# A change to a kernel

A Trainium2 kernel in raw Bass. Each change is traced through the code before it is run; then its result is given, and at the end why.

## The inputs

From the reference program:

~~~python
D_MODEL = 2048
BATCH = 1
SEQ = 256
DEPTH = 4
N_MIXERS = 4
N_SSD = (DEPTH + 3) // 4
N_FOX = (DEPTH + 2) // 4
N_MLA = (DEPTH + 1) // 4
N_S5 = DEPTH // 4
ALPHA = (2.0 * DEPTH) ** 0.25
BETA = (8.0 * DEPTH) ** -0.25
LN_EPS = 1e-5
RMS_EPS = 1e-6
Q_BLOCK = 128
SSD_EXPAND = 2
SSD_D_INNER = SSD_EXPAND * D_MODEL
SSD_HEADDIM = 64
SSD_HEADS = SSD_D_INNER // SSD_HEADDIM
SSD_GROUPS = 8
SSD_STATE = 128
SSD_CONV = 4
SSD_CHUNK = 128
SSD_CONV_DIM = SSD_D_INNER + 2 * SSD_GROUPS * SSD_STATE
SSD_IN_DIM = SSD_D_INNER + SSD_CONV_DIM + SSD_HEADS
DT_PROJ_SCALE = 0.1
FOX_HEADS = 16
FOX_HEAD_DIM = D_MODEL // FOX_HEADS
FOX_WIDTH = FOX_HEADS * FOX_HEAD_DIM
FOX_IN_DIM = 4 * FOX_WIDTH + FOX_HEADS
FGATE_PROJ_SCALE = 0.1
MLA_HEADS = 16
MLA_Q_RANK = 512
MLA_KV_RANK = 512
MLA_NOPE = 128
MLA_ROPE = 64
MLA_V = 128
MLA_WIDTH = MLA_HEADS * MLA_V
MLA_IN_DIM = MLA_Q_RANK + MLA_KV_RANK + MLA_ROPE + MLA_WIDTH
ROPE_BASE = 10000.0
S5_WIDTH = D_MODEL
S5_GROUP = 16
def setup_inputs(seed=0):
    out = dict(first_inputs(seed))
    for name, value in second_inputs(seed + 1).items():
        if name != "x":
            out[name + "_2"] = value
    return out
def setup_inputs(seed=0):
    import zlib
    import numpy as np
    out = dict(_drawn_inputs(seed))
    spreads = {}
    factors = {'ssd_conv_b': 5.59,
     'ssd_norm_w': 8.0,
     'mla_q_norm': 8.0,
     'mla_kv_norm': 8.0,
     's5_lambda_re': 64.0,
     's5_lambda_im': 64.0,
     's5_log_step': 64.0,
     's5_b_re': 64.0,
     's5_b_im': 64.0,
     's5_c_re': 64.0,
     's5_c_im': 64.0,
     's5_d': 6.666,
     's5_w_glu': 2.892,
     's5_b_glu': 8.0,
     'g_mix_2': 3.149,
     'diff_lambda_2': 4.531,
     'diff_subln_2': 5.566,
     'g_cross_2': 8.0,
     'g_mem_2': 8.0,
     'g_ffn_2': 4.094,
     'conv_b_2': 28.654,
     'g_final_2': 7.703}
    for name, (base, spread) in spreads.items():
        noise = np.random.default_rng([zlib.crc32(name.encode()), seed]).standard_normal(out[name].shape)
        drawn = base * np.exp(spread * noise) if base else spread * noise
        out[name] = jnp.asarray(drawn.astype(out[name].dtype))
    for name, factor in factors.items():
        out[name] = (out[name] * factor).astype(out[name].dtype)
    return out
~~~

## The kernel

This version passes the check below. Parts that the changes do not touch are left out, as marked.

~~~python
from contextlib import ExitStack
import numpy as np
import concourse.bass as bass
from concourse import mybir
F32 = mybir.dt.float32
F32R = mybir.dt.float32r
I32 = mybir.dt.int32
ACT = mybir.ActivationFunctionType
ALU = mybir.AluOpType
AX = mybir.AxisListType
P = 128
T = 256
TT = T // P
D = 2048
KC = D // P
N = 512
# ... lines 17 to 21 left out
LN_EPS, RMS_EPS = 1e-5, 1e-6
# ... lines 23 to 32 left out
CKV_SLOT = S5_SLOT + 64
# ... lines 34 to 37 left out
def weight_stream(w):
# ... lines 39 to 50 left out
    def columns(m, *ranges, rows=D):
        for r in range(0, rows, 4 * P):
            put(*[(m, r, 4, c, n) for c, n in ranges])
    def rows(m, r, k):
        for c in range(0, D, N):
# ... lines 56 to 73 left out
    for b in range(5):
        for h in range(4 * b, min(4 * b + 4, FOX_HEADS)):
            columns(w["fox_w_in"], *[(i * D + h * P, P) for i in range(4)])
            if h == 0:
                narrow(w["fox_w_in"][:, 4 * D:])
# ... lines 79 to 119 left out
    for r in range(0, D, 4 * P):
# ... lines 121 to 181 left out
    add = np.zeros((16, 512), np.float32)
# ... lines 183 to 186 left out
def arrays(w):
    w = {k: np.asarray(v) for k, v in w.items()}
    one = {k: v[0] if v.ndim > 1 and v.shape[0] == 1 else v for k, v in w.items()}
    def cols(m):
        return np.ascontiguousarray(m.reshape(-1, P).T)
    con, hot, add = shape_constants()
    taps = np.concatenate([one["ssd_conv_w"], one["ssd_conv_b"][None]]).reshape(5, 48, P).transpose(2, 0, 1)
    ff = np.concatenate([one["conv_w_2"], one["conv_b_2"][None]]).reshape(4, 44, P).transpose(2, 0, 1)
    return {
# ... lines 196 to 211 left out
        "s5_b": np.stack([one[k].reshape(64, P, 16).transpose(1, 0, 2).reshape(P, 1024)
                          for k in ("s5_b_re", "s5_b_im")], 1).reshape(P, D),
        "s5_c": np.stack([one[k].transpose(0, 2, 1).reshape(64, P, 16).transpose(1, 0, 2).reshape(P, 1024)
                          for k in ("s5_c_re", "s5_c_im")], 1).reshape(P, D),
# ... lines 216 to 236 left out
def wait(engine, sem, at, k=0):
# ... lines 238 to 261 left out
def program(nc, a, keep):
    def sb(name, shape, dt=F32, within=keep):
        return within.enter_context(nc.sbuf_tensor(name, shape, dt))
    def sem(name):
        return keep.enter_context(nc.semaphore(name))
    acc = sb("acc", [P, TT, D])
# ... lines 268 to 272 left out
    gain = sb("gain", [P, D])
    offs = sb("offs", [P, D])
# ... lines 275 to 284 left out
    mstats = sb("mstats", [P, TT, 4, 6])
    mv = sb("mv", [P, TT, 2])
    powin = sb("powin", [P, 4])
# ... lines 288 to 296 left out
    with ExitStack() as s:
        src = sb("src", [P, TT, D], within=s)
# ... lines 299 to 326 left out
    with ExitStack() as s:
        nat = sb("nat", [P, 2, TT, N], within=s)
# ... lines 329 to 333 left out
        probT = sb("probT", [P, 512], within=s)
# ... lines 335 to 367 left out
        with ExitStack() as s2:
            toep = sb("toep", [P, 16, 384], within=s2)
            with ExitStack() as s3:
                rows2 = sb("rows2", [P, D], within=s3)
                rhot = sb("rhot", [48, N], within=s3)
                rvec = sb("rvec", [MIX_HEADS, N], within=s3)
                rtab = sb("rtab", [48, 16], within=s3)
            memk = sb("memk", [P, MEM_HEADS, T], within=s2)
            memv = small[:, :, :].rearrange("p (t c) n -> p t (c n)", t=TT)
            toep_row = toep[:, :, :].rearrange("p h t -> p (h t)")
            cprob = toep_row[:, 0:D].rearrange("p (h q k) -> p h q k", h=MEM_HEADS, q=TT)
            cprobT = toep_row[:, D:2 * D].rearrange("p (h n) -> p h n", h=MEM_HEADS)
            cmax = sb("cmax", [P, MEM_HEADS, TT], within=s2)
            csum = sb("csum", [P, MEM_HEADS, TT], within=s2)
            lrow = sb("lrow", [P, 4, 64], within=s2)
            lprod = sb("lprod", [P, 2, 64], within=s2)
            lam = sb("lam", [P, 4], within=s2)
            subg = sb("subg", [P, 1], within=s2)
            knat = sb("knat", [P, TT, N], within=s2)
    memory = (offs, rows2)
    with ExitStack() as s:
        uy5 = sb("uy5", [P, KC + 1, T], within=s)
        z5 = sb("z5", [P, KC, T], within=s)
        bs5 = sb("bs5", [P, 2, 4, 4, 32], within=s)
        cs5 = sb("cs5", [P, 2, 4, 5, 32], within=s)
        wb5 = sb("wb5", [P, 2, 4, P], within=s)
        bg5 = sb("bg5", [P, KC], within=s)
        halfpi = sb("halfpi", [P, 16], within=s)
        pows5 = sb("pows5", [P, 2, 5, 2, 64], within=s)
        w5 = sb("w5", [P, 4, T], within=s)
        trig5 = sb("trig5", [P, 2, T], within=s)
        co5 = sb("co5", [P, 2, 64], within=s)
        d5 = sb("d5", [P, 64], within=s)
        spare = small[:, :, :].rearrange("p c n -> p (c n)")
        par5 = spare[:, 0:192].rearrange("p (a t) -> p a t", a=3)
        tmp5 = spare[:, 192:704].rearrange("p (a t) -> p a t", a=8)
        q5 = bs5[:, :, :, :, :].rearrange("p x j s i -> p (x j) (s i)").rearrange("p (k b) t -> p k (b t)", b=2)
        tz5 = cs5[:, :, :, :, :].rearrange("p x j n i -> p (x j n i)")[:, 0:4 * T].rearrange("p (k t) -> p k t", k=4)
        b5 = gain[:, :].rearrange("p (c t i) -> p c t i", c=2, i=16)
        c5 = offs[:, :].rearrange("p (c t i) -> p c t i", c=2, i=16)
        q4 = small[:, :, :].rearrange("p c n -> p (c n)").rearrange("p (a t) -> p a t", a=4)
    with ExitStack() as s:
        natg = sb("natg", [P, TT, N], within=s)
        natu = sb("natu", [P, TT, N], within=s)
        gc = sb("gc", [P, 4, T], within=s)
        tg = sb("tg", [P, 4, T], within=s)
        hh = sb("hh", [P, 4, T], within=s)
        fw = sb("fw", [P, 4, 44], within=s)
        fwg = sb("fwg", [P, 4, 4], within=s)
    banks = keep.enter_context(nc.psum_tensor("banks", [P, 8, N], F32))
    bank = [banks[:, i, :] for i in range(8)]
    pairs = [(bank[0], bank[1]), (bank[2], bank[3])]
    COPIES = 32
    acs_dram = nc.dram_tensor("acs_scratch", [SSD_HEADS, T], F32, kind="Internal").ap()
    cum_dram = nc.dram_tensor("cum_scratch", [FOX_HEADS, T], F32, kind="Internal").ap()
    turns_dram = nc.dram_tensor("turns_scratch", [16, P, T], F32, kind="Internal").ap()
    rvec_dram = nc.dram_tensor("rvec_scratch", [COPIES, MIX_HEADS, N], F32, kind="Internal").ap()
    raw_loaded = [sem(f"raw_loaded{i}") for i in range(RAWS)]
    hi_ready = sem("hi_ready")
    lo_ready = sem("lo_ready")
    slots_used = sem("slots_used")
    free = [sem("pair0_free"), sem("pair1_free")]
    params_loaded = sem("params_loaded")
    ident_loaded = sem("ident_loaded")
    x_loaded = [sem(f"x_loaded{tt}") for tt in range(TT)]
    norm_loaded = sem("norm_loaded")
    src_ready = sem("src_ready")
    xt_done = sem("xt_done")
# ... lines 436 to 441 stand in the diff
    act_done = sem("act_done")
    pe_asked = sem("pe_asked")
    kpeT_done = sem("kpeT_done")
    nat_ready = sem("nat_ready")
    head_nat = sem("head_nat")
    lat_done = sem("lat_done")
    lath_ready = sem("lath_ready")
    latl_ready = sem("latl_ready")
    dt_asked = sem("dt_asked")
    dt_exp = sem("dt_exp")
    dt_rows = sem("dt_rows")
    dt_turned = sem("dt_turned")
    dt_ready = sem("dt_ready")
    gate_rows = sem("gate_rows")
    cum_done = sem("cum_done")
    cum_stored = sem("cum_stored")
    cumk_loaded = sem("cumk_loaded")
    kpe_rows = sem("kpe_rows")
    kpe_turned = sem("kpe_turned")
    out_stored = sem("out_stored")
    turned = sem("turned")
    conv_ready = sem("conv_ready")
    tanh_ready = sem("tanh_ready")
    x_silu = sem("x_silu")
    back_done = sem("back_done")
    bnat_ready = sem("bnat_ready")
    xdt_ready = sem("xdt_ready")
    cb_done = sem("cb_done")
    cb_ready = sem("cb_ready")
    acs_stored = sem("acs_stored")
    arow_loaded = sem("arow_loaded")
    seg_ready = sem("seg_ready")
    decay_ready = sem("decay_ready")
    m_ready = sem("m_ready")
    ydiag_done = sem("ydiag_done")
    y_read = sem("y_read")
    state_done = sem("state_done")
    state_ready = sem("state_ready")
    yoff_done = sem("yoff_done")
    gated = sem("gated")
    squared = sem("squared")
    normed = sem("normed")
    yt_done = sem("yt_done")
    yh_ready = sem("yh_ready")
    yl_ready = sem("yl_ready")
    qkT_done = sem("qkT_done")
    qkT_ready = sem("qkT_ready")
    scores_done = sem("scores_done")
    logits_ready = sem("logits_ready")
    probs_ready = sem("probs_ready")
    mixed_ready = sem("mixed_ready")
    probT_done = sem("probT_done")
    probT_ready = sem("probT_ready")
    pv_done = sem("pv_done")
    head_ready = sem("head_ready")
    headT_done = sem("headT_done")
    headh_ready = sem("headh_ready")
    headl_ready = sem("headl_ready")
    rope_ready = sem("rope_ready")
    rvec_ready = sem("rvec_ready")
    rvec_stored = sem("rvec_stored")
    toep_loaded = sem("toep_loaded")
    par_loaded = sem("par_loaded")
    step_ready = sem("step_ready")
    theta_ready = sem("theta_ready")
    sines_ready = sem("sines_ready")
    norm5_ready = sem("norm5_ready")
    s5_loaded = sem("s5_loaded")
# ... lines 510 to 589 left out
    def first_lows(pool, slot, r):
        pool.wait_ge(src_ready, 4 * (r - 1) + 2)
        for n in range(slot, slot + (1 if slot == S5_SLOT else 2)):
# ... lines 593 to 607 left out
        wl = WL[:, place, 0:chunks * width].rearrange("p (k n) -> p k n", k=chunks)
        lo, hi = cols or (0, width)
        for k in only or range(chunks):
            for tt in tts:
                out = pairs[pair][tt][:, lo:hi]
                at = slice(tt * P, tt * P + P)
                start, stop = first and k == 0, last and k == chunks - 1
                nc.tensor.matmul(out, xh[:, k0 + k, at], wh[:, k, lo:hi], start=start, stop=False)
                nc.tensor.matmul(out, xh[:, k0 + k, at], wl[:, k, lo:hi], start=False, stop=False)
                ins = nc.tensor.matmul(out, xl[:, k0 + k, at], wh[:, k, lo:hi], start=False, stop=stop)
        if done:
            ins.then_inc(slots_used, 1)
    def products_across(pe, n, pair, s, ks=range(4)):
        wait(pe, lo_ready, n, 1)
        place = n.first % PARTS
        wh = WH[:, place, :].rearrange("p (k n) -> p k n", k=4)
        wl = WL[:, place, :].rearrange("p (k n) -> p k n", k=4)
        for k in ks:
            for c in range(4):
                out = banks[:, 2 * pair + c // 2, (c % 2) * T:(c % 2) * T + T]
                at = slice(c * P, c * P + P)
                start, stop = s == 0 and k == 0 and c % 2 == 0, s == 3 and k == 3 and c % 2 == 1
                nc.tensor.matmul(out, wh[:, k, at], XH[:, 4 * s + k, :], start=start, stop=False)
                nc.tensor.matmul(out, wl[:, k, at], XH[:, 4 * s + k, :], start=False, stop=False)
                ins = nc.tensor.matmul(out, wh[:, k, at], XL[:, 4 * s + k, :], start=False, stop=stop)
        if ks[-1] == 3:
            ins.then_inc(slots_used, 1)
    def out_products_of(pe, claims, n, c, pair, chunks=4, first=0):
        wait(pe, free[pair], claims.claim(pair))
        products(pe, n.plus(c), chunks, N, pair, True, True, YH, YL, k0=first)
    def begin_half(pe, claims, slot, chunks, begun, c, upto):
        if begun[c] == 0 and c % 2 == 0:
            wait(pe, free[c // 2], claims.claim(c // 2))
        half_products(pe, At(slot + c), chunks, bank[c][:, :], 0, range(begun[c], upto))
        begun[c] = upto
    def last_products(pe, claims, slot, i, source, chunks=4, begun=(0, 0, 0, 0)):
        for tt in range(TT):
            for c in range(4):
                if c % 2 == 0 and (tt or not begun[c]):
                    wait(pe, free[c // 2], claims.claim(c // 2))
                rest = range(0 if tt else begun[c], chunks)
                half_products(pe, At(slot + c), chunks, bank[c][:, :], tt, rest).then_inc(slots_used if tt else half_done, 1)
                if tt == 1 and c == 2 and i is not None:
                    turn_groups(pe, i, source, 0, 2)
        if i is not None:
            turn_groups(pe, i, source, 2, 4)
    def half_products(pe, n, chunks, out, tt, ks):
        wait(pe, lo_ready, n, 1)
        place = n.first % PARTS
        wh = WH[:, place, 0:chunks * N].rearrange("p (k n) -> p k n", k=chunks)
        wl = WL[:, place, 0:chunks * N].rearrange("p (k n) -> p k n", k=chunks)
        at = slice(tt * P, tt * P + P)
        for k in ks:
            nc.tensor.matmul(out, YH[:, k, at], wh[:, k, :], start=k == 0, stop=False)
            nc.tensor.matmul(out, YH[:, k, at], wl[:, k, :], start=False, stop=False)
            ins = nc.tensor.matmul(out, YL[:, k, at], wh[:, k, :], start=False, stop=k == chunks - 1)
        return ins
    def first_products(pe, claims, n, width, pair, i, source):
        wait(pe, free[pair], claims.claim(pair))
        for s in range(2):
            pe.wait_ge(xl_ready, 8 * i + s + 1)
            products(pe, n.plus(s), 4, width, pair, s == 0, False, k0=4 * s, tts=(0,), done=False)
        turn_groups(pe, i, source, 4, 6)
        for s in range(2):
            pe.wait_ge(xl_ready, 8 * i + 4 + s + 1)
            products(pe, n.plus(s), 4, width, pair, s == 0, False, k0=4 * s, tts=(1,))
            turn_groups(pe, i, source, 6 + s, 7 + s)
        pe.wait_ge(xl_ready, 8 * i + 7)
# ... lines 676 to 682 stand in the diff
        else:
            dve.wait_ge(slots_used, slot + c + 1)
        at = acc[:, tt, c * N:c * N + N]
# ... lines 686 to 693 stand in the diff
        for tt in range(TT):
            at = acc[:, tt, c * N:c * N + N]
            ins = nc.vector.tensor_tensor(at, at, pairs[pair][tt][:, :], ALU.add)
        ins.then_inc(free[pair], 1)
    def evacuate(act, dst, pair, n, width=N):
        wait(act, slots_used, n, 1)
        for tt in range(TT):
            ins = nc.scalar.activation(dst[:, tt, 0:width], pairs[pair][tt][:, 0:width], ACT.Copy)
        ins.then_inc(free[pair], 1)
    asked = {"act": 0, "pe": 0, "pow": 0}
    served_pe, served_act, served_pool = [0], [0], [0]
    def ask(kind):
        asked[kind] += 1
        return asked[kind]
    def narrow_products(pe, n, out):
        wait(pe, lo_ready, n, 1)
        place = n.first % PARTS
        wh = WH[:, place, :].rearrange("p (k n) -> p k n", k=KC)
        wl = WL[:, place, :].rearrange("p (k n) -> p k n", k=KC)
        for k in range(KC):
            nc.tensor.matmul(out, wh[:, k, :], XH[:, k, :], start=k == 0, stop=False)
            nc.tensor.matmul(out, wl[:, k, :], XH[:, k, :], start=False, stop=False)
            ins = nc.tensor.matmul(out, wh[:, k, :], XL[:, k, :], start=False, stop=k == KC - 1)
        ins.then_inc(slots_used, 1)
    def turn_groups(pe, i, source, lo, hi):
        for q in range(lo, hi):
            tt, c = q // 4, 4 * (q % 4)
            if i == 0:
                pe.wait_ge(x_loaded[tt], 16)
                pe.wait_ge(ident_loaded, 16)
            else:
                pe.wait_ge(src_ready, 4 * turn_after[i] + 2 * tt + c // 8 + 1)
            wait(pe, xl_ready, 8 * i + q - 3)
            for k in range(4):
                ins = nc.tensor.transpose(bank[4 + q % 4][:, k * P:k * P + P],
                                          rows_of(source, tt, slice((c + k) * P, (c + k + 1) * P)), ident)
            ins.then_inc(xt_done, 1)
    def turn_high(act, i, lo=0, hi=8):
        for q in range(lo, hi):
            tt, c = q // 4, 4 * (q % 4)
            if i == 5:
                act.wait_ge(slots_used, CKV_SLOT + 2 * (q % 4) + 2)
            act.wait_ge(xt_done, 8 * i + q + 1)
            nc.scalar.activation(XH[:, c:c + 4, tt * P:tt * P + P],
                                 bank[4 + q % 4][:, :].rearrange("p (k t) -> p k t", k=4), ACT.Copy).then_inc(xh_ready, 1)
    def turn_low(dve, i, lo=0, hi=8):
        for q in range(lo, hi):
            tt, c = q // 4, 4 * (q % 4)
            dve.wait_ge(xh_ready, 8 * i + q + 1)
            at = (slice(None), slice(c, c + 4), slice(tt * P, tt * P + P))
            nc.vector.tensor_tensor(XL[at], bank[4 + q % 4][:, :].rearrange("p (k t) -> p k t", k=4),
                                    XH[at].bitcast(F32), ALU.subtract).then_inc(xl_ready, 1)
    def scale_residual(dve):
        for tt in range(TT):
            nc.vector.tensor_scalar(acc[:, tt, :], acc[:, tt, :], ALPHA, None, ALU.mult)
        dve.drain()
    turn_after = {0: 0, 1: 0, 2: 1, 3: 2, 4: 3, 5: 5, 6: 6, 7: 7}
    HALVES = [(tt, slice(h * D // 2, (h + 1) * D // 2)) for tt in range(TT) for h in range(2)]
    def statistics(dve, source, c):
# ... lines 753 to 769 stand in the diff
            dve.wait_ge(lo_ready, slot + 3 + LEAD)
            split_low(dve, At(slot + 3 + LEAD))
# ... lines 772 to 783 stand in the diff
        split_high(act, At(slot + 3 + LEAD))
        if i is not None:
            turn_high(act, i, 4, 6)
            split_high(act, At(slot + 4 + LEAD), True)
            turn_high(act, i, 6, 8)
    def aggregate(dve, tt, of=stats):
        dve.drain()
        nc.vector.bn_aggr(mv[:, tt, :], of[:, tt, :, :].rearrange("p c s -> p (c s)"))
        dve.drain()
    def layer_norm(r):
        def norm(dve, tt):
            aggregate(dve, tt)
            nc.vector.tensor_scalar(powin[:, tt:tt + 1], mv[:, tt, 1:2], LN_EPS, None, ALU.add).then_inc(pow_asked, 1)
            dve.wait_ge(norm_loaded, norm_count[r])
            halves = [at for t, at in HALVES if t == tt]
            for at in halves:
                nc.vector.scalar_tensor_tensor(acc[:, tt, at], acc[:, tt, at], mv[:, tt, 0:1], gain[:, at],
                                               ALU.subtract, ALU.mult)
            dve.drain()
            dve.wait_ge(pow_done, ask("pow"))
            for at in halves:
                nc.vector.scalar_tensor_tensor(acc[:, tt, at], acc[:, tt, at], powout[:, tt:tt + 1], offs[:, at],
                                               ALU.mult, ALU.add).then_inc(src_ready, 1)
        return norm
    def rows_of(x, tt, at):
# ... lines 809 to 820 stand in the diff
                if t == tt:
                    nc.vector.scalar_tensor_tensor(rows_of(target, tt, at), rows_of(source, tt, at), powout[:, one],
                                                   gain[:, at], ALU.mult, ALU.mult).then_inc(src_ready, 1)
        return norm
    def power(pool, count, lo=0, hi=TT):
        wait(pool, pow_asked, count)
        nc.gpsimd.tensor_tensor(powout[:, lo:hi], powin[:, lo:hi], con[:, C_NHALF:C_NHALF + hi - lo],
                                ALU.pow).then_inc(pow_done, 1)
    def norm_powers(pool, slot=None, r=None):
        for tt in range(TT):
            served_pool[0] += 1
            power(pool, served_pool[0], tt, tt + 1)
            if tt == 0 and slot is not None:
                first_lows(pool, slot, r)
    LAYER_NORMS = (1, 2, 3, 5)
    norm_count = {}
    loads = 0
    for r in range(1, 10):
        loads += 32 if r in LAYER_NORMS else 16
        norm_count[r] = loads
    def load_norm(pool, r):
        if r > 1:
            pool.wait_ge(src_ready, 4 * (r - 1))
        pool.dma_start(gain[:, :], a["gains"][r - 1, :].partition_broadcast(P)).then_inc(norm_loaded, 16)
        if r in LAYER_NORMS:
            pool.dma_start(offs[:, :], a["ln_b"][LAYER_NORMS.index(r), :].partition_broadcast(P)).then_inc(norm_loaded, 16)
    def ssd_tensor(pe, claims):
        def turn_rows():
            pe.wait_ge(dt_rows, 1)
            for i, rows in enumerate((dtT, acsT, eaT)):
                for c in range(TT):
                    at = (i * TT + c) * 64
                    ins = nc.tensor.transpose(bank[6][:, at:at + 64], rows[:, c * P:c * P + P], ident[0:64, 0:64])
            ins.then_inc(dt_turned, 1)
        def turn_out(g):
            wait(pe, normed, g, 1)
            for k in range(4):
                for tt in range(TT):
                    ins = nc.tensor.transpose(bank[6 + k // 2][:, (k % 2) * T + tt * P:(k % 2) * T + tt * P + P],
                                              yn[:, tt, k * P:k * P + P], ident)
            ins.then_inc(yt_done, 1)
        def diagonal(g, c):
            wait(pe, m_ready, g.times(4), 2 * c + 2)
            wait(pe, xdt_ready, g, 1)
            if c == 1:
                wait(pe, state_ready, g, 1)
            for e in range(E8):
                ins = nc.tensor.matmul(bank[4 + c][:, e * 64:e * 64 + 64], em[:, c, e, :],
                                       xdt[:, c, e * 64:e * 64 + 64], start=True, stop=True)
            ins.then_inc(ydiag_done, 1)
        def group(g, n, first, last):
            if not first:
                turn_out(g.plus(-1))
            wait(pe, free[1], claims.claim(1))
            for s in range(4):
                products(pe, n.plus(s), 4, N, 1, s == 0, s == 3, k0=4 * s)
            if first:
                turn_rows()
            wait(pe, free[0], claims.claim(0))
            products(pe, n.plus(4), 4, N, 0, True, False)
            wait(pe, nat_ready, g.times(2), 1)
            wait(pe, y_read, g.times(3))
            if first:
                pe.wait_ge(dt_ready, 1)
            else:
                wait(pe, yl_ready, g)
            for k in range(6):
                for tt in range(TT):
                    source = natx[:, tt, k * P:k * P + P] if k < 4 else natbc[:, tt, (k - 4) * P:(k - 3) * P]
# ... lines 890 to 925 left out
        first_products(pe, claims, At(0), 256, 0, 0, acc)
# ... lines 927 to 935 left out
        last_products(pe, claims, FOX_SLOT - 4, 1, acc)
    def ssd_scalar(act):
# ... lines 938 to 957 left out
        def group(g, n, first, last):
# ... lines 959 to 996 left out
            for tt in range(TT):
                ins = nc.scalar.activation(tz[:, tt, :], yn[:, tt, :], ACT.Square, accum_out=ss[:, tt:tt + 1])
# ... lines 999 to 1016 left out
        last_splits(act, FOX_SLOT - 4, 1)
# ... lines 1018 to 1021 left out
    def ssd_vector(dve):
# ... lines 1023 to 1086 left out
        def group(g, n, first, last):
# ... lines 1088 to 1185 left out
            nc.vector.tensor_scalar(powin[:, 0:TT], ss[:, :], 1.0 / (4 * N), RMS_EPS, ALU.mult,
                                    ALU.add).then_inc(pow_asked, 1)
# ... lines 1188 to 1203 left out
        last_out(dve, FOX_SLOT - 4, 1, layer_norm(1))
# ... lines 1205 to 1223 left out
    MLA_HEAD, MIX_HEAD, CROSS_HEAD = 16, 32, 48
# ... lines 1225 to 1231 left out
    def turn_qk(pe, m, p, kind):
# ... lines 1233 to 1237 left out
        for j, at in enumerate((0, K_AT[kind])):
            for tt in range(TT):
                ins = nc.tensor.transpose(bank[4][:, j * T + tt * P:j * T + tt * P + P],
                                          nat[:, p, tt, at:at + P], ident)
# ... lines 1242 to 1268 left out
    def values(pe, m, p, kind):
        wait(pe, probT_ready, m, 1)
        wait(pe, headl_ready, m)
        v = [nat[:, p, tt, V_AT[kind]:V_AT[kind] + P] for tt in range(TT)]
        nc.tensor.matmul(bank[7][:, 0:P], probT[:, 0:P], v[0], start=True, stop=True)
        nc.tensor.matmul(bank[7][:, P:T], probT[:, P:2 * P], v[0], start=True, stop=False)
        nc.tensor.matmul(bank[7][:, P:T], probT[:, 2 * P:3 * P], v[1], start=False, stop=True).then_inc(pv_done, 1)
    def turn_head(pe, m):
        wait(pe, head_ready, m, 1)
        for tt in range(TT):
            ins = nc.tensor.transpose(bank[7][:, T + tt * P:T + tt * P + P], yh[:, tt, :], ident)
        ins.then_inc(headT_done, 1)
    def head_to_sbuf(act, m, p, pair, n, kind):
        wait(act, slots_used, n, 1)
        wait(act, head_ready, m, -1)
        for tt in range(TT):
            ins = nc.scalar.activation(nat[:, p, tt, 0:WIDTH[kind]], pairs[pair][tt][:, 0:WIDTH[kind]], ACT.Copy)
        ins.then_inc(free[pair], 1)
        act.drain()
        if kind == "fox":
            nc.scalar.activation(tzh[:, p, :, :], nat[:, p, :, 384:512], ACT.Tanh, scale=0.5).then_inc(head_nat, 1)
        else:
            act.drain().then_inc(head_nat, 1)
    def exponentials(act, m, kind):
        wait(act, logits_ready, m, 1)
        wait(act, probT_done, m)
        for c in range(2 if kind == "diff" else 1):
            for q, lo, keys in ((0, 0, P), (1, P, T)):
                nc.scalar.activation((prob, prob2)[c][:, lo:lo + keys], (logit, logit2)[c][:, lo:lo + keys], ACT.Exp,
                                     bias=nmax[:, c, q:q + 1], accum_out=psum_[:, c, q:q + 1])
# ... lines 1299 to 1310 left out
    def logits(dve, m, kind):
# ... lines 1312 to 1333 left out
        for c in range(2 if kind == "diff" else 1):
            for q, lo, keys in ((0, 0, P), (1, P, T)):
                ins = nc.vector.tensor_reduce(nmax[:, c, q:q + 1], (logit, logit2)[c][:, lo:lo + keys], axis=AX.X,
# ... lines 1337 to 1351 left out
    def probs_to_sbuf(dve, m, kind):
# ... lines 1353 to 1357 left out
        nc.vector.tensor_copy(probT[:, 0:384], bank[6][:, 0:384]).then_inc(probT_ready, 1)
    def head_output(dve, m, p, kind, place):
        if kind == "fox":
            nc.vector.scalar_tensor_tensor(zz[:, :, :], tzh[:, p, :, :], 1.0, nat[:, p, :, 384:512], ALU.add, ALU.mult)
# ... lines 1362 to 1364 left out
        for tt in range(TT):
# ... lines 1366 to 1379 left out
        nc.vector.tensor_reduce(ay[:, :], zz[:, :, :], axis=AX.X, op=ALU.add)
        dve.drain()
        nc.vector.tensor_scalar(powin[:, 0:TT], ay[:, :], 1.0 / P, RMS_EPS, ALU.mult, ALU.add).then_inc(pow_asked, 1)
        wait(dve, pow_done, m, 1 - MIX_HEAD + POWERS_BEFORE_MIX)
        for tt in range(TT):
# ... lines 1385 to 1391 left out
    def fox_tensor(pe, claims):
        def turn_gates():
            pe.wait_ge(gate_rows, 1)
            for tt in range(TT):
                nc.tensor.transpose(bank[7][:, T + tt * 16:T + tt * 16 + 16], cumT[:, tt * P:tt * P + P],
                                    ident[0:16, 0:16])
            for h in range(2):
                ins = nc.tensor.matmul(bank[6][:, h * T:h * T + T], ident[0:16, h:h + 1].to_broadcast([16, P]), cumT[:, :],
                                       start=True, stop=True)
            ins.then_inc(cum_done, 1)
        def body(m, n, first):
            o = 0
            for h in range(4):
                pair, p = h % 2, h % 2
                before, two = not (first and h == 0), not (first and h < 2)
                if first and h == 0:
                    first_products(pe, claims, n, N, pair, 1, acc)
                else:
                    wait(pe, free[pair], claims.claim(pair))
                for s in range(4):
                    if not (first and h == 0):
                        products(pe, n.plus(4 * h + s + o), 4, N, pair, s == 0, s == 3, k0=4 * s)
                    if s == 0 and two:
                        turn_head(pe, m.plus(h - 2))
                    if s == 0 and before:
                        turn_qk(pe, m.plus(h - 1), 1 - p, "fox")
                    if s == 1 and before:
                        scores(pe, m.plus(h - 1), "fox")
                    if s == 2 and before:
                        turn_probs(pe, m.plus(h - 1), "fox")
                    if s == 3 and before:
                        values(pe, m.plus(h - 1), 1 - p, "fox")
                    if s == 0 and first and h == 1:
                        turn_gates()
                if h == 0 and first:
                    narrow_products(pe, n.plus(4), bank[7][:, 0:T])
                    o = 1
                if h == 1 and not first:
                    o = 4
                    wait(pe, headl_ready, m)
                    for c in range(4):
                        out_products_of(pe, claims, n.plus(8), c, c % 2)
        body(At(0), At(FOX_SLOT), True)
        with pe.Fori(1, 4) as it:
            claims.loop(it, (4, 4))
            body(At(0, 4, it), At(FOX_SLOT - 3, 20, it), False)
            claims.end(3)
        last_heads_tensor(pe, claims, FOX_HEADS - 1, "fox", MLA_SLOT - 4, 2, acc)
    def last_heads_tensor(pe, claims, m, kind, slot, i, source, chunks=4, begun=None):
        begun = begun or [0, 0, 0, 0]
        def begin(c, upto):
            begin_half(pe, claims, slot, chunks, begun, c, upto)
        turn_head(pe, At(m - 1))
        turn_qk(pe, At(m), m % 2, kind)
        if chunks == 4:
            pe.wait_ge(headl_ready, m - 1)
            begin(0, 2)
        scores(pe, At(m), kind)
        pe.wait_ge(headl_ready, m)
        begin(0, chunks - 1)
        begin(1, chunks - 1)
        turn_probs(pe, At(m), kind)
        begin(2, chunks - 1)
        values(pe, At(m), m % 2, kind)
        begin(3, chunks - 1)
        turn_head(pe, At(m))
        pe.wait_ge(headl_ready, m + 1)
        last_products(pe, claims, slot, i, source, chunks, begun)
    def last_heads_scalar(act, m, kind, slot, i, places=4):
        place = m % places
        head_high(act, At(m - 1), (m - 1) % places, kind)
# ... lines 1463 to 1469 stand in the diff
        head_low(dve, At(m - 1), (m - 1) % places, kind)
        if kind == "flat":
            split_low(dve, At(slot + LEAD - 1))
        logits(dve, At(m), kind)
        split_low(dve, At(slot + LEAD))
# ... lines 1475 to 1481 stand in the diff
            act.wait_ge(act_asked, served_act[0])
            nc.scalar.activation(f2[:, :], f2[:, :], ACT.Exp, scale=-1.0)
            act.drain()
            nc.scalar.activation(f3[:, :], f2[:, :], ACT.Ln, bias=1.0).then_inc(act_done, 1)
        def body(m, n, first):
            o = 0
            for h in range(4):
                p = h % 2
                before, two = not (first and h == 0), not (first and h < 2)
                for s in range(4):
                    split_high(act, n.plus(4 * h + s + o + LEAD))
                    if s == 0 and two:
                        head_high(act, m.plus(h - 2), (h - 2) % 4, "fox")
                    if s == 1 and before:
                        exponentials(act, m.plus(h - 1), "fox")
                head_to_sbuf(act, m.plus(h), p, p, n.plus(4 * h + 3 + o), "fox")
                if h == 0 and first:
                    split_high(act, n.plus(4 + LEAD))
                    forget_gates()
                    o = 1
                if h == 1 and not first:
                    o = 4
                    for c in range(4):
                        split_high(act, n.plus(8 + c + LEAD))
        body(At(0), At(FOX_SLOT), True)
        with act.Fori(1, 4) as it:
            body(At(0, 4, it), At(FOX_SLOT - 3, 20, it), False)
        last_heads_scalar(act, FOX_HEADS - 1, "fox", MLA_SLOT - 4, 2)
    def fox_vector(dve):
        def forget_gates(n):
            dve.wait_ge(params_loaded, 16 * 6)
            wait(dve, slots_used, n, 1)
            nc.vector.tensor_scalar(f1[:, :], bank[7][0:16, 0:T], fcol[:, 0:1], None, ALU.add)
            dve.drain()
            nc.vector.scalar_tensor_tensor(f2[:, :], f1[:, :], -1.0, f1[:, :], ALU.mult, ALU.max).then_inc(act_asked, 1)
            dve.wait_ge(act_done, ask("act"))
            nc.vector.tensor_scalar(lf[:, :], f2[:, :], 1.0, None, ALU.add)
            dve.drain()
            nc.vector.reciprocal(cumT[:, :], lf[:, :])
            nc.vector.scalar_tensor_tensor(lf[:, :], lf[:, :], -1.0, f2[:, :], ALU.add, ALU.subtract)
            dve.drain()
            nc.vector.tensor_tensor(lf[:, :], lf[:, :], cumT[:, :], ALU.mult)
            dve.drain()
            nc.vector.tensor_tensor(f3[:, :], f3[:, :], lf[:, :], ALU.subtract)
            dve.drain()
            nc.vector.scalar_tensor_tensor(lf[:, :], f1[:, :], 0.0, f3[:, :], ALU.min, ALU.subtract)
            dve.drain()
            for c in range(TT):
                if c:
                    dve.drain()
                nc.vector.tensor_tensor_scan(cumT[:, c * P:c * P + P], ones[0:16, :], lf[:, c * P:c * P + P],
                                             cumT[:, P - 1:P] if c else 0.0, ALU.mult, ALU.add)
            dve.drain().then_inc(gate_rows, 1)
        def gate_columns():
            dve.wait_ge(cum_done, 1)
            nc.vector.tensor_copy(cumq[:, :, :].rearrange("p t h -> p (t h)"), bank[7][:, T:T + 32])
            nc.vector.tensor_copy(cumk[:, 0:2, :].rearrange("p h t -> p (h t)"), bank[6][:, :])
            dve.drain()
        def body(m, n, first):
            o = 0
            for h in range(4):
                p = h % 2
                before, two = not (first and h == 0), not (first and h < 2)
                for s in range(4):
                    split_low(dve, n.plus(4 * h + s + o + LEAD))
                    if s == 0 and two:
                        head_low(dve, m.plus(h - 2), (h - 2) % 4, "fox")
                    if s == 0 and before:
# ... lines 1550 to 1576 left out
    def mla_tensor(pe, claims):
        first_products(pe, claims, At(MLA_SLOT), N, 0, 2, acc)
# ... lines 1579 to 1586 left out
        for tt in range(TT):
# ... lines 1588 to 1601 left out
        for tt in range(TT):
# ... lines 1603 to 1675 left out
        m, begun = At(MIX_HEAD - 2), [0, 0, 0, 0]
# ... lines 1677 to 1679 left out
        begin_half(pe, claims, S5_SLOT - 4, 4, begun, 0, 1)
        begin_half(pe, claims, S5_SLOT - 4, 4, begun, 1, 1)
        turn_probs(pe, m, "mla")
        begin_half(pe, claims, S5_SLOT - 4, 4, begun, 2, 1)
        values(pe, m, 0, "mla")
        last_heads_tensor(pe, claims, MIX_HEAD - 1, "mla", S5_SLOT - 4, 3, acc, 4, begun)
    def mla_scalar(act):
# ... lines 1687 to 1698 left out
        for j in range(2):
            for tt in range(TT):
                nc.scalar.activation(probT[:, :], lat[:, j, tt, :], ACT.Square, accum_out=psum_[:, j, tt:tt + 1])
# ... lines 1702 to 1777 left out
    def mla_vector(dve):
# ... lines 1779 to 1783 left out
        for tt in range(TT):
# ... lines 1785 to 1810 left out
        nc.vector.tensor_scalar(powin[:, :], psum_[:, :, :].rearrange("p j t -> p (j t)"), 1.0 / N, RMS_EPS, ALU.mult,
                                ALU.add).then_inc(pow_asked, 1)
# ... lines 1813 to 1831 left out
        def turn_queries(m, p):
            wait(dve, head_nat, m, 1)
            wait(dve, qkT_done, m)
            rotate(nat[:, p, :, :], 128, qpe).then_inc(rope_ready, 1)
# ... lines 1836 to 1929 left out
    def s5_tensor(pe, claims):
# ... lines 1931 to 1976 left out
        turn_groups(pe, 3, acc, 4, 6)
        for i in range(4):
            pe.wait_ge(xl_ready, 28 + i + 1)
            across(i)
            if i < 2:
                turn_groups(pe, 3, acc, 6 + i, 7 + i)
# ... lines 1983 to 2164 left out
    def s5_vector(dve):
# ... lines 2166 to 2282 left out
        def add_outs(j, i, swap=0):
            for c in range(4):
                split_to(i + c + LEAD)
                add_out(dve, At(n + i), c, (c + swap) % 2)
                if j < 2:
                    nc.vector.bn_stats(mstats[:, j, c, :], memory[j][:, c * N:c * N + N])
# ... lines 2289 to 2298 left out
        memory_norm(dve, 0, mstats)
# ... lines 2300 to 2305 left out
        memory_norm(dve, 1, mstats)
# ... lines 2307 to 2310 left out
        slot = CKV_SLOT - 4
        for c in range(4):
# ... lines 2313 to 2315 left out
            add_out(dve, At(slot), c, c % 2)
            statistics(dve, acc, c)
# ... lines 2318 to 2442 left out
    def memory_vector(dve):
        residual, mixed = layer_norm(5), rms_norm(6, acc, src)
# ... lines 2445 to 2451 left out
        nc.vector.tensor_reduce(lam[:, 2:4], lprod[:, :, :], axis=AX.X, op=ALU.add).then_inc(act_asked, 1)
        residual(dve, 1)
        split_low(dve, At(CKV_SLOT + 2 + LEAD))
        for tt in range(TT):
            split_low(dve, At(CKV_SLOT + 3 + 2 * tt + LEAD))
            for c in range(4):
                nc.vector.bn_stats(stats[:, tt, c, :], acc[:, tt, c * N:c * N + N])
# ... lines 2459 to 2466 left out
        for tt in range(TT):
# ... lines 2468 to 2569 left out
    def mix_vector(dve):
# ... lines 2571 to 2603 left out
        last_heads_vector(dve, CROSS_HEAD - 1, "flat", CROSS_SLOT - 4, 6, rms_norm(7, acc, src), 2)
# ... lines 2605 to 2610 left out
    def cross_tensor(pe, claims):
# ... lines 2612 to 2614 left out
        for h in HEADS:
            for tt in range(TT):
                ins = nc.tensor.transpose(bank[4 + h // 2][:, (h % 2) * T + tt * P:(h % 2) * T + tt * P + P],
                                          nat[:, 0, tt, h * P:h * P + P], ident)
        ins.then_inc(cqT_done, 1)
        qT = nat[:, 1, :, :].rearrange("p t (h n) -> p (t h) n", n=T)
# ... lines 2621 to 2643 left out
        for h in HEADS:
            for tt in range(TT):
                ins = nc.tensor.transpose(bank[4 + h // 2][:, (h % 2) * T + tt * P:(h % 2) * T + tt * P + P],
                                          nat[:, 0, tt, h * P:h * P + P], ident)
# ... lines 2648 to 2650 left out
    def cross_scalar(act):
        for s in range(4):
            split_high(act, At(CROSS_SLOT + s + LEAD))
        evacuate(act, nat[:, 0, :, :], 0, At(CROSS_SLOT + 3))
        act.drain().then_inc(cq_nat, 1)
        for h in HEADS:
            act.wait_ge(cmax_ready, h + 1)
            for tt in range(TT):
                ins = nc.scalar.activation(cprob[:, h, tt, :], bank[CROSS_BANKS[h]][:, tt * T:tt * T + T], ACT.Exp,
                                           scale=SCALE["flat"], bias=cmax[:, h, tt:tt + 1],
                                           accum_out=csum[:, h, tt:tt + 1])
# ... lines 2662 to 2666 left out
        last_splits(act, CROSS_SLOT + 4, 7)
    def cross_vector(dve):
# ... lines 2669 to 2671 left out
        qT = nat[:, 1, :, :].rearrange("p t (h n) -> p (t h n)", n=T)
# ... lines 2673 to 2675 left out
        for h in HEADS:
            dve.wait_ge(cs_done, h + 1)
            nc.vector.tensor_reduce(cmax[:, h, :], bank[CROSS_BANKS[h]][:, :].rearrange("p (t k) -> p t k", t=TT),
                                    axis=AX.X, op=ALU.max, negate=True)
# ... lines 2680 to 2687 left out
        for tt in range(TT):
            ins = nc.vector.tensor_tensor(nat[:, 0, tt, :].rearrange("p (h n) -> p h n", n=P),
# ... lines 2690 to 2698 left out
        last_out(dve, CROSS_SLOT + 4, 7, rms_norm(8, acc, src))
# ... lines 2700 to 2745 left out
    def ffn_scalar(act):
# ... lines 2747 to 2773 left out
        last_splits(act, SLOTS - 4, None)
    def ffn_vector(dve):
# ... lines 2776 to 2829 left out
        last_out(dve, SLOTS - 4, None, rms_norm(9, acc, src))
    block = keep.enter_context(nc.Block())
    @block.sync
    def _(sp):
        def load_x(tt):
            sp.dma_start(acc[:, tt, :], a["x"][tt * P:tt * P + P, :]).then_inc(x_loaded[tt], 16)
# ... lines 2836 to 2850 left out
        for tt in range(TT):
# ... lines 2852 to 2945 left out
    def _(pe):
        claims = Claims()
        turn_groups(pe, 0, acc, 0, 4)
# ... lines 2949 to 2956 left out
def kernel(**inputs):
# ... lines 2958 to 2964 left out
    a["y"] = nc.dram_tensor("out_y", (T, D), F32, kind="ExternalOutput").ap()
    build(nc, a)
    result = run_bass_kernel_spmd(nc, [ins], core_ids=[0])
    return result.results[0]["out_y"].reshape(1, T, D)
~~~

## The check

Each version is built for the chip and then run in the instruction-level simulator with its race detector on. The run must end, and the outputs must be finite and agree with the reference within bounds. A version can fail by a data race, a semaphore race, a deadlock, NaN or inf, wrong values, a read of memory that it has not written, or a refusal by the build. The simulator fills memory that was never written with NaN and refuses most reads of bytes that still belong to an earlier tile.

## Change 1, to the kernel above

~~~diff
--- before.py
+++ after.py
@@ -436,6 +436,8 @@
     xh_ready = sem("xh_ready")
     xl_ready = sem("xl_ready")
     half_done = sem("half_done")
+    half_added = sem("half_added")
+    squares_done = sem("squares_done")
     pow_asked = sem("pow_asked")
     pow_done = sem("pow_done")
     act_asked = sem("act_asked")
@@ -676,7 +678,7 @@
         products(pe, n.plus(2), 4, width, pair, False, False, k0=8)
         pe.wait_ge(xl_ready, 8 * i + 8)
         products(pe, n.plus(3), 4, width, pair, False, True, k0=12)
-    def add_half(dve, slot, tt, c):
+    def add_half(dve, slot, tt, c, squares=False):
         if tt == 0:
             half_count[0] += 1
             dve.wait_ge(half_done, half_count[0])
@@ -686,8 +688,18 @@
         ins = nc.vector.tensor_tensor(at, at, bank[c][:, :], ALU.add)
         if c % 2:
             ins.then_inc(free[c // 2], 1)
+        if squares:
+            dve.drain().then_inc(half_added, 1)
+            return
         dve.drain()
         nc.vector.bn_stats(stats[:, tt, c, :], at)
+    def square_half_of(act, tt, c):
+        act.wait_ge(half_added, 4 * tt + c + 1)
+        if c:
+            act.drain()
+        nc.scalar.activation(nat[:, 1, tt, :], acc[:, tt, c * N:c * N + N], ACT.Square, accum_out=mstats[:, tt, c, 0:1])
+        if c == 3:
+            act.drain().then_inc(squares_done, 1)
     half_count = [0]
     def add_out(dve, n, c, pair):
         wait(dve, slots_used, n, c + 1)
@@ -753,17 +765,17 @@
         dve.drain()
         for tt in range(TT):
             nc.vector.bn_stats(stats[:, tt, c, :], source[:, tt, c * N:c * N + N])
-    def last_out(dve, slot, i, norm, begun=False):
+    def last_out(dve, slot, i, norm, begun=False, squares=False):
         if not begun:
             split_low(dve, At(slot + LEAD))
         for c in range(4):
-            add_half(dve, slot, 0, c)
+            add_half(dve, slot, 0, c, squares)
         norm(dve, 0)
         for c in range(3):
-            add_half(dve, slot, 1, c)
+            add_half(dve, slot, 1, c, squares)
         if i is not None:
             turn_low(dve, i, 0, 2)
-        add_half(dve, slot, 1, 3)
+        add_half(dve, slot, 1, 3, squares)
         norm(dve, 1)
         if i is not None:
             turn_low(dve, i, 2, 6)
@@ -772,12 +784,21 @@
             turn_low(dve, i, 6, 7)
             split_low(dve, At(slot + 4 + LEAD), True)
             turn_low(dve, i, 7, 8)
-    def last_splits(act, slot, i, begun=False):
+    def last_splits(act, slot, i, begun=False, squares=False):
         if not begun:
             split_high(act, At(slot + LEAD))
+        if squares:
+            for c in range(4):
+                square_half_of(act, 0, c)
         split_high(act, At(slot + 1 + LEAD))
+        if squares:
+            for c in range(2):
+                square_half_of(act, 1, c)
         if i is not None:
             turn_high(act, i, 0, 2)
+        if squares:
+            for c in range(2, 4):
+                square_half_of(act, 1, c)
         split_high(act, At(slot + 2 + LEAD))
         if i is not None:
             turn_high(act, i, 2, 4)
@@ -809,12 +830,18 @@
         return x[tt][:, at] if isinstance(x, tuple) else x[:, tt, at]
     def rms_norm(r, source, target):
         def norm(dve, tt, of=stats):
-            aggregate(dve, tt, of)
             one = slice(tt, tt + 1)
-            nc.vector.tensor_tensor(powin[:, one], mv[:, tt, 0:1], mv[:, tt, 0:1], ALU.mult)
-            dve.drain()
-            nc.vector.scalar_tensor_tensor(powin[:, one], powin[:, one], RMS_EPS, mv[:, tt, 1:2], ALU.add,
-                                           ALU.add).then_inc(pow_asked, 1)
+            if r == 7:
+                dve.wait_ge(squares_done, tt + 1)
+                nc.vector.tensor_reduce(powin[:, one], mstats[:, tt, :, 0], axis=AX.X, op=ALU.add)
+                dve.drain()
+                nc.vector.tensor_scalar(powin[:, one], powin[:, one], 1.0 / D, RMS_EPS, ALU.mult, ALU.add).then_inc(pow_asked, 1)
+            else:
+                aggregate(dve, tt, of)
+                nc.vector.tensor_tensor(powin[:, one], mv[:, tt, 0:1], mv[:, tt, 0:1], ALU.mult)
+                dve.drain()
+                nc.vector.scalar_tensor_tensor(powin[:, one], powin[:, one], RMS_EPS, mv[:, tt, 1:2], ALU.add,
+                                               ALU.add).then_inc(pow_asked, 1)
             dve.wait_ge(norm_loaded, norm_count[r])
             dve.wait_ge(pow_done, ask("pow"))
             for t, at in HALVES:
@@ -1463,7 +1490,7 @@
         split_high(act, At(slot + LEAD))
         exponentials(act, At(m), kind)
         head_high(act, At(m), place, kind)
-        last_splits(act, slot, i, True)
+        last_splits(act, slot, i, True, squares=i == 6)
     def last_heads_vector(dve, m, kind, slot, i, norm, places=4):
         place = m % places
         qk_to_sbuf(dve, At(m), kind)
@@ -1475,7 +1502,7 @@
         probs_to_sbuf(dve, At(m), kind)
         head_output(dve, At(m), m % 2, kind, place)
         head_low(dve, At(m), place, kind)
-        last_out(dve, slot, i, norm, True)
+        last_out(dve, slot, i, norm, True, squares=i == 6)
     def fox_scalar(act):
         def forget_gates():
             served_act[0] += 1
~~~

### Trace

1. Hunks in order.
 - Two semaphores are added, `half_added` and `squares_done`.
 - `add_half` gains `squares`: a drain that increments `half_added` takes the place of drain plus `bn_stats` into `stats`.
 - New `square_half_of` on ScalarE: reads `acc[:, tt, c*512..]`, writes `nat[:, 1, tt, :]` and `mstats[:, tt, c, 0:1]`.
 - `last_out` passes the flag to its eight `add_half` calls.
 - `last_splits` places eight squares among its splits and turns.
 - `rms_norm` with r == 7 reduces `mstats` into `powin` instead of calling `aggregate`.
 - `last_heads_scalar` and `last_heads_vector` set the flag when `i == 6`.

2. Do the flag and r == 7 select the same place? Printed `last_heads` calls have i = 2 (fox), i = 3 (mla) and, for mix, `last_heads_vector(dve, CROSS_HEAD - 1, "flat", CROSS_SLOT - 4, 6, rms_norm(7, acc, src), 2)`. The norm with r = 7 is built there, and `last_out` for cross uses 8 and ffn 9 with squares False. The ScalarE call for mix is left out, but the six-argument form needs the same i for its `turn_high` counts. The selection agrees.

3. Semaphore values. VectorE runs c = 0..3 with tt = 0, giving `half_added` 1, 2, 3, 4; then tt = 1 gives 5, 6, 7, a `turn_low`, and 8. ScalarE waits `4 * tt + c + 1`: 1..4, then 5, 6, then 7, 8. `squares_done` rises once at (0,3) and once at (1,3); the norm waits for tt + 1, so 1 and 2. Each semaphore has one incrementing engine and one waiting engine, in straight code outside any Fori. No wait can be met by a different increment.

4. Can the new waits form a cycle at the first half? VectorE stops in `norm(0)` for `squares_done` 1. ScalarE, after `head_high(47)` , takes squares (0,0)..(0,3), which need only `half_added` 1..4, already ahead of that norm on VectorE. Those adds need `half_done` from PE, whose tt = 0 products need weights of slots up to slot + 3. ScalarE now delays `split_high(slot + 1 + LEAD)` until those squares are done. Could PE need that slot? The low split of a following slot is tied in `first_lows` to `pool.wait_ge(src_ready, 4 * (r - 1) + 2)`, the completion of `norm(0)` itself. Had PE needed that slot for tt = 0, the earlier passing order would already have been circular. The exact LEAD line is left out, but this dependence closes it.

5. Second half. VectorE: adds (1,0), (1,1), (1,2), then `turn_low(6, 0, 2)`, then add (1,3), then `norm(1)`. ScalarE: squares (1,0), (1,1) need 5 and 6, both before the `turn_low`; then `turn_high(6, 0, 2)` needs `xt_done` from PE, which issues groups 0 and 1 after the tt = 1, c = 2 product and needs `src_ready` from `norm(0)`. That raises `xh_ready`, letting VectorE through to add (1,3) and value 8. Then (1,2) and (1,3) run. Had both squares (1,2), (1,3) stood before `turn_high`, there would be a cycle; they stand after it. PE's c = 3 product comes after the groups, and its bank was freed by the first-half pair-1 add. No cycle.

6. Pool between the norms: `power` for tt = 0, `first_lows` for two slots, `power` for tt = 1. Does the second low need a high split that is behind a square that is behind the power? `split_high(slot + 2 + LEAD)` follows square (1,3), which needs only add (1,3), placed before `norm(1)` asks for power. The chain add, square, split, low, power, norm runs forward. Closed.

7. Scratch `nat[:, 1, tt, :]`. Head 47 has p = 47 % 2 = 1, so this is a live head's storage. Its readers are PE `turn_qk` and `values`. PE `values(47)` precedes `turn_head(47)` and the products' last chunks; VectorE's `add_half(0,0)` waits for the `half_done` of a product issued after `values`, and the Trainium skill's TensorE page states that matmuls complete in program order. VectorE's own `head_output` is earlier in its queue than the drain that raises `half_added`. So `half_added >= 1` covers all of them. The earlier ScalarE write in `head_to_sbuf` is followed by `act.drain()`.

8. Next user of that scratch: `qT = nat[:, 1, :, :]` in `cross_vector`, written on VectorE after `norm(1)` has waited `squares_done` 2, raised by a drain. Squares of one tt overwrite the same scratch; `if c: act.drain()` separates them, and tt = 0 and 1 use separate rows. Closed.

9. `acc`. Each square reads bytes that VectorE drained before the increment. Could VectorE rewrite them meanwhile? After tt = 0 it adds only to tt = 1 columns, and `norm` r = 7 writes `src`. Any later change of `acc` on VectorE follows `squares_done` 2. Concurrent reads of `acc` are harmless.

10. `mstats`. Its previous use is VectorE `bn_stats` and `memory_norm`, earlier in the same queue and covered by `half_added`. The new reads, `mstats[:, tt, :, 0]`, are four elements with step 6, all four written by `accum_out` before the drain that raises `squares_done`. Nothing unwritten is read. The shape [P, 4] reduces to [P, 1], float32 throughout.

11. Removed block: `aggregate` brought two drains. `stats` and `mv` are no longer used on this path. Are the sums in `acc` still drained before the final scaling? `dve.drain().then_inc(half_added, 1)` follows every add. The in-place `powin` update has a drain between reduce and scale. The previous `powin` reader on Pool, for the last `"diff"` head, was awaited through `pow_done` in `head_output`. One `pow_asked` increment per tt remains, so Pool's counts hold.

12. Values: the sum of 4 × 512 squares over D = 2048 plus `RMS_EPS` equals mean² + variance + eps, the former quantity. `accum_out` with Square is already used for `ss` with no clearing in the printed lines, and ScalarE reading and writing SBUF is legal. No SBUF is added; two semaphores against the Trainium skill's 256 per core is small growth, though the total is partly hidden.

13. Nothing fails on the printed lines. The riskiest new access is the ScalarE write to `nat[:, 1, ...]` over head 47's storage, closed by `act.wait_ge(half_added, 4 * tt + c + 1)` behind `head_output`. The forecast is that the version passes.

Verdict before the run: it passes the check (chance of passing: 89 in 100).

### Result

The version failed with a data race.

~~~text
RaceCondition: Single-core race (core 0)
WRITE(nat) without proper synchronization with prior op READ(src) which is PE instruction #13624, but this WRITE is only synchronized with PE instructions through #13593.
Prior Instruction I-16747 :  PE Matmult wait:S[xl_ready]>=48 out=[dt.float32@banks_set+3584:[[4096, 128], [1, 128]]] in=[dt.float32@con_set:[[1252, 128], [1, 128]], dt.float32@src_set+1536:[[4096, 128], [1, 128]]] start_tensor_calc=True stop_tensor_calc=True is_transpose=True tile_size=(128, 128) tile_position=(0, 0) 
Current Instruction I-2976 : ACT Activation wait:S[half_added]>=5 out=[dt.float32@nat_set+1536:[[2048, 128], [1, 512]], dt.float32@mstats_set+24:[[48, 128], [1, 1]]] in=[dt.float32@acc_set+2048:[[4096, 128], [1, 512]], 0, 1, 0] func=ActivationFunctionType.Square 
  Fil
~~~

## Trying a fix

The current instruction is the ACT Square with `half_added>=5`, tt = 1 and c = 0, writing `nat[:, 1, 1, :]` at `nat_set+1536`. The prior one is PE #13624, a transpose for turn 6, group 3 (48 = 8 * 6 + 3 - 3), reading `src[:, 0, 1536:1664]`. ACT is ordered only after PE #13593. `src` and `nat` each come first in sibling ExitStacks, so they share bytes, very likely from one base. `norm(dve, 0)` fills `src[:, 0, :]`; tt = 1 squares then land on its last 512 columns, possibly before group 3 reads them. The scratch destination in `square_half_of` set this off. One repair is scratch that is dead until the matching norm writes it. `src[:, tt, 2 * N:3 * N]` is that: for tt = 1, `norm(dve, 1)` overwrites it only after `squares_done` 2. The message's tail is cut.

~~~diff
--- before.py
+++ after.py
@@ -698,5 +698,6 @@
         if c:
             act.drain()
-        nc.scalar.activation(nat[:, 1, tt, :], acc[:, tt, c * N:c * N + N], ACT.Square, accum_out=mstats[:, tt, c, 0:1])
+        nc.scalar.activation(src[:, tt, 2 * N:3 * N], acc[:, tt, c * N:c * N + N], ACT.Square,
+                             accum_out=mstats[:, tt, c, 0:1])
         if c == 3:
             act.drain().then_inc(squares_done, 1)
~~~

For tt = 0 the scratch likely stays on the bytes of `nat[:, 1, 0, :]`, and that write raised no message. For tt = 1 it leaves `src[:, 0, :]`, which PE transposes, and uses the half that `norm(dve, 1)` fills after `squares_done` 2. Waits, counts and SBUF size stay the same. The new risk is a left-out tensor under `src[:, 1, 1024:1536]` still in use after `half_added` 5. Head 47 is finished by then, so this weighs little. Chance of passing: 87 in 100.

The patched version passed the check.

The run confirms that the new scratch meets no live bytes that the check can see; the patched version was not run on a chip. The patch cures the fault: it moves one destination and takes back no part of the change. That both tensors start at one base, and that nothing live lies under `src[:, 1, 1024:1536]`, were guesses about left-out lines, and the pass agrees with them.

## Why change 1 failed

A write over shared bytes has to be ordered against every access under either name: after the last reader of contents that are still wanted, and before the write that next fills the bytes. `half_added` 5 comes after `norm(0)` has filled `src[:, 0, :]`, and nothing orders the square that waits for it after the transposes of group 3. The rule comes from the scopes: a later `with ExitStack() as s:` block may reuse the addresses of a closed one. Before the change, nothing printed on this path wrote `nat` between `norm(0)` and the transposes. The result on a chip could be harmed (not run): the Trainium skill's overview page calls unsynced access to the same memory a real hazard.

The trace in hindsight. Step 7 treated the scratch only as "a live head's storage", and step 8 named `qT = nat[:, 1, :, :]` as its next user, then closed on "tt = 0 and 1 use separate rows". Both followed the name `nat` and did not ask what else lies at its address. The separate rows of step 8 are real, but its next user is wrong: on shared bytes `norm(0)` and the transposes of `src[:, 0, :]` come before `qT`.

Step 9 even records that `norm` r = 7 "writes `src`", without relating `src` to `nat`. The printed shapes show the overlap: 2 × 2 × 512 = 2048 elements per partition is the size of one tt half of `src`.

Step 5 is right that there is no cycle, but that does not show the squares ordered after group 3, which PE turns after the last product and whose columns the message names. Step 13 was wrong to call the write to `nat[:, 1, ...]` closed: it rested on `half_added`, which protects against head 47's readers and not against these later ones. The patched version keeps that wait and all the counts, and changes only where the squares land.

To carry over. When a change borrows a buffer as scratch, find every name whose allocation scope can share its address, and order the new write against the reads and writes under those names as well, for each iteration's own row.
